# A change to a kernel

A Trainium2 kernel in Tile. Each change is traced through the code before it is run; then its result is given, and at the end why.

## The inputs

From the reference program:

~~~python
D_MODEL = 1024
BATCH = 1
SEQ = 1024
DEPTH = 2
GRID_W = 64
CTX_LEN = 256
N_FOURIER_GROUPS = 4
FOURIER_GROUP_DIM = D_MODEL // 8
FOURIER_WIDTH = N_FOURIER_GROUPS * FOURIER_GROUP_DIM
N_SGU_HEADS = 4
SGU_HEAD_DIM = D_MODEL // 8
SGU_WIDTH = N_SGU_HEADS * SGU_HEAD_DIM
CHUNK = 128
EVEN_IN_WIDTH = FOURIER_WIDTH + 2 * SGU_WIDTH
EVEN_OUT_WIDTH = FOURIER_WIDTH + SGU_WIDTH
NA_HEADS = 16
NA_HEAD_DIM = D_MODEL // NA_HEADS
WIN_H = 8
WIN_W = 16
D_FF = 2816
CONV_W = 3
N_MOD = 6
EPS = 1e-6
NEG_INF = -1e30
N_EVEN = (DEPTH + 1) // 2
N_ODD = DEPTH // 2
kernel_name = "hybrid_fourier_sgu_natten_dit"
_drawn_inputs = setup_inputs
def setup_inputs(seed: int = 0) -> dict:
    key = jax.random.key(seed)
    ks = jax.random.split(key, 24)
    nrm = jax.random.normal
    D = D_MODEL
    return {
        "x": nrm(ks[0], (BATCH, SEQ, D), jnp.float32),
        "c": nrm(ks[1], (BATCH, D), jnp.float32),
        "ctx": nrm(ks[2], (BATCH, CTX_LEN, D), jnp.float32),
        "c_ctx": nrm(ks[3], (D,), jnp.float32),
        "norm1_g": 1.0 + 0.1 * nrm(ks[4], (DEPTH, D), jnp.float32),
        "norm2_g": 1.0 + 0.1 * nrm(ks[5], (DEPTH, D), jnp.float32),
        "ada_w": 0.5 * D ** -0.5 * nrm(ks[6], (DEPTH, D, N_MOD * D), jnp.float32),
        "ada_b": 0.02 * nrm(ks[7], (DEPTH, N_MOD * D), jnp.float32),
        "even_w_in": D ** -0.5 * nrm(ks[8], (N_EVEN, D, EVEN_IN_WIDTH), jnp.float32),
        "even_w_s": CHUNK ** -0.5 * nrm(ks[9], (N_EVEN, N_SGU_HEADS, CHUNK, CHUNK), jnp.float32),
        "even_b_s": 1.0 + 0.1 * nrm(ks[10], (N_EVEN, N_SGU_HEADS, CHUNK), jnp.float32),
        "even_w_out": EVEN_OUT_WIDTH ** -0.5 * nrm(ks[11], (N_EVEN, EVEN_OUT_WIDTH, D), jnp.float32),
        "odd_w_qkv": D ** -0.5 * nrm(ks[12], (N_ODD, D, 3 * D), jnp.float32),
        "odd_q_g": 1.0 + 0.1 * nrm(ks[13], (N_ODD, NA_HEAD_DIM), jnp.float32),
        "odd_k_g": 1.0 + 0.1 * nrm(ks[14], (N_ODD, NA_HEAD_DIM), jnp.float32),
        "odd_rpb": 0.1 * nrm(ks[15], (N_ODD, NA_HEADS, 2 * WIN_H - 1, 2 * WIN_W - 1), jnp.float32),
        "odd_w_o": D ** -0.5 * nrm(ks[16], (N_ODD, D, D), jnp.float32),
        "ffn_w_up": D ** -0.5 * nrm(ks[17], (DEPTH, D, 2 * D_FF), jnp.float32),
        "ffn_conv_w": CONV_W ** -0.5 * nrm(ks[18], (DEPTH, CONV_W, D_FF), jnp.float32),
        "ffn_conv_b": 0.02 * nrm(ks[19], (DEPTH, D_FF), jnp.float32),
        "ffn_w_down": D_FF ** -0.5 * nrm(ks[20], (DEPTH, D_FF, D), jnp.float32),
    }
def setup_inputs(seed=0):
    import zlib
    import numpy as np
    out = dict(_drawn_inputs(seed))
    spreads = {}
    factors = {'ctx': 2.769,
     'even_b_s': 3.456,
     'odd_q_g': 8.0,
     'odd_k_g': 8.0,
     'odd_rpb': 29.066,
     'ffn_conv_b': 8.0}
    for name, (base, spread) in spreads.items():
        noise = np.random.default_rng([zlib.crc32(name.encode()), seed]).standard_normal(out[name].shape)
        drawn = base * np.exp(spread * noise) if base else spread * noise
        out[name] = __import__('jax').numpy.asarray(drawn.astype(out[name].dtype))
    for name, factor in factors.items():
        out[name] = (out[name] * factor).astype(out[name].dtype)
    return out
~~~

## The kernel

This version passes the check below. Parts that the changes do not touch are left out, as marked.

~~~python
import math
from contextlib import ExitStack
import concourse.bass as bass
import concourse.tile as tile
from concourse import mybir
from concourse.masks import make_identity
from concourse._compat import with_exitstack
F32 = mybir.dt.float32
F32R = mybir.dt.float32r
AF = mybir.ActivationFunctionType
ALU = mybir.AluOpType
PSUM = bass.MemoryType.PSUM
P = 128
D = 1024
KD = D // P
NL = 1024
NCX = 256
NMOD = 6
DFF = 2816
NF = DFF // P
HEADS = 16
HD = 64
NPAIR = HEADS // 2
EPS = 1e-6
GRID_W = 64
ROWS = 16
CB = 8
SPAR = 1
PASSES = ((0, 0), (0, 1), (1, 0))
def f32(ap):
    return ap.bitcast(F32)
class Net:
    def __init__(self, ctx, tc, a):
        self.ctx, self.tc, self.nc, self.a = ctx, tc, tc.nc, a
        self.uid = 0
    def nm(self, s):
        self.uid += 1
        return f"{s}_{self.uid}"
    def t(self, pool, shape, tag, dtype=F32, bufs=None):
        if bufs is None:
            bufs = self.psbufs.get(tag)
        kw = {} if bufs is None else {"bufs": bufs}
        return pool.tile(shape, dtype, tag=tag, name=self.nm(tag), **kw)
    def split(self, h, l, src):
        self.nc.scalar.activation(h, src, AF.Copy)
        self.nc.vector.tensor_tensor(l, src, f32(h), ALU.subtract)
    def weights(self, src):
        nc = self.nc
        raw = self.t(self.wpool, [P, KD, P], "wr", bufs=2)
        nc.sync.dma_start(raw, src.rearrange("(k p) n -> p k n", p=P))
        w = self.t(self.wpool, [P, 2, KD, P], "wh", F32R, bufs=2)
        self.split(w[:, 0], w[:, 1], raw)
        return lambda part, k: w[:, part, k, :]
    def ffn_weights(self, layer, pool, bufs):
        res = []
        for lo in (0, DFF):
            raw = self.t(self.wpool, [P, KD, P], "wr", bufs=2)
            self.nc.sync.dma_start(raw, self.a["ffn_w_up"][layer][:, lo:lo + P].rearrange("(k p) n -> p k n", p=P))
            ts = []
            for i in range(2):
                ts.append(self.t(pool, [P, 2, 4, P], "wd", F32R, bufs=bufs))
                self.split(ts[i][:, 0], ts[i][:, 1], raw[:, 4 * i:4 * i + 4])
            res.append(lambda part, k, ts=ts: ts[k // 4][:, part, k % 4, :])
        return res
    def proj(self, items, srcs, order=range(KD), by_block=False, hooks=None):
        nc = self.nc
        order = list(order)
        hooks = hooks or {}
        if by_block:
            for i, s in enumerate(srcs):
                some = [(w, outs[i:i + 1]) for w, outs in items if len(outs) > i]
                self.proj(some, [s], order, hooks=hooks if i == 0 else None)
            return
        for ki, k in enumerate(order):
            for w, outs in items:
                for pi, (wp, sp) in enumerate(PASSES):
                    for s, o in zip(srcs, outs):
                        nc.tensor.matmul(o, w(wp, k), s(k, sp),
                                         start=(ki == 0 and pi == 0),
                                         stop=(ki == len(order) - 1 and pi == 2))
            if ki in hooks:
                hooks[ki]()
    def mm3(self, out, l, r, first=True, last=True):
        nc = self.nc
        for i, (a, b) in enumerate(PASSES):
            nc.tensor.matmul(out, l[a], r[b], start=(first and i == 0), stop=(last and i == 2))
    def rows(self, sp):
        nc, a = self.nc, self.a
        cp = self.cpool
        self.ident = self.t(cp, [P, P], "ident")
        make_identity(nc, self.ident)
        self.sT = self.t(cp, [P, KD, 32], "sT")
        nc.gpsimd.memset(self.sT, 0.0)
        r1 = self.t(sp, [P, P], "r1")
        rows = [("c", a["c"].rearrange("b (k p) -> (b k) p", p=P)),
                ("cc", a["c_ctx"].rearrange("(k p) -> k p", p=P)),
                ("n1", a["norm1_g"].rearrange("l (k p) -> (l k) p", p=P)),
                ("n2", a["norm2_g"].rearrange("l (k p) -> (l k) p", p=P)),
                ("cb", a["ffn_conv_b"].rearrange("l (k p) -> (l k) p", p=P))]
        self.at = at = {}
        n = 0
        for i, (key, ap) in enumerate(rows):
            at[key] = n
            (nc.sync if i % 2 == 0 else nc.scalar).dma_start(r1[n:n + ap.shape[0], :], ap)
            n += ap.shape[0]
        r2 = self.t(sp, [P, P], "r2")
        nc.scalar.dma_start(r2[0:96, :], a["ada_b"].rearrange("l (k p) -> (l k) p", p=P))
        self.rws = [(r1, n), (r2, 96)]
    def setup(self, sp):
        nc, tc, a = self.nc, self.tc, self.a
        cp = self.cpool
        self.ones = self.t(cp, [P, P], "ones")
        nc.gpsimd.memset(self.ones, 1.0 / D)
        blk = self.t(sp, [P, P], "blkf")
        nc.gpsimd.memset(blk, 0.0)
        nc.gpsimd.memset(blk[0:HD, 0:HD], 1.0 / HD)
        nc.gpsimd.memset(blk[HD:P, HD:P], 1.0 / HD)
        self.blk = self.t(cp, [P, P], "blk", F32R)
        nc.vector.tensor_copy(self.blk, blk)
        self.eps = self.t(cp, [P, 1], "eps")
        nc.gpsimd.memset(self.eps, EPS)
        at = self.at
        r3 = self.t(sp, [P, P], "r3")
        nc.scalar.dma_start(r3[0:66, :], a["ffn_conv_w"][0].rearrange("w (k p) -> (w k) p", p=P))
        for i, g in enumerate(("odd_q_g", "odd_k_g")):
            nc.scalar.dma_start(r3[66 + i:67 + i, 0:HD], a[g])
            nc.scalar.dma_start(r3[66 + i:67 + i, HD:P], a[g])
        r4 = self.t(sp, [P, P], "r4")
        nc.scalar.dma_start(r4[0:66, :], a["ffn_conv_w"][1].rearrange("w (k p) -> (w k) p", p=P))
        self.rws += [(r3, 68), (r4, 66)]
        cols = []
        for r, m in self.rws:
            pt = self.t(self.ps, [P, 512], "pq")
            nc.tensor.transpose(pt[:, :m], r[:m, :], self.ident[:m, :m])
            c = self.t(cp, [P, m], f"cols{len(cols)}")
            nc.vector.tensor_copy(c, pt[:, :m])
            cols.append(c)
            if len(cols) == 1:
                nc.scalar.activation(self.sT[:, :, 0], c[:, 0:8], AF.Silu)
                nc.scalar.activation(self.sT[:, :, 1], c[:, 8:16], AF.Silu)
        k1, self.adab, c3, c4 = cols
        self.n1g = k1[:, at["n1"]:at["n1"] + 16]
        self.n2g = k1[:, at["n2"]:at["n2"] + 16]
        self.convb = k1[:, at["cb"]:at["cb"] + 44]
        self.convw = (c3[:, 0:66], c4[:, 0:66])
        self.kg = c3[:, 67:68]
        self.qg = self.t(cp, [P, 1], "qg")
        nc.vector.tensor_scalar(self.qg, c3[:, 66:67], -(HD ** -0.5), None, ALU.mult)
        self.mod = self.t(cp, [P, 2, 2, NMOD, KD], "mod")
        self.gs = self.t(cp, [P, 2, 2, 2, KD], "gs")
    def ada(self, layer, j, pool):
        nc, a = self.nc, self.a
        acc = self.t(self.ps, [P, 512], "pq")
        for k in range(KD):
            w = self.t(pool, [P, D], "adaw", bufs=3)
            nc.sync.dma_start(w, a["ada_w"][layer, k * P:(k + 1) * P, j * D:(j + 1) * D])
            for q in range(4):
                nc.tensor.matmul(acc[32 * q:32 * q + 32, 0:256], self.sT[:, k, :], w[:, 256 * q:256 * q + 256],
                                 start=(k == 0), stop=(k == KD - 1), tile_position=(0, 32 * q))
            yield
        m = self.t(self.cpool, [P, 256], "adam")
        nc.vector.tensor_copy(m, acc[:, 0:256])
        tr = self.t(self.ps, [P, 512], "pq")
        for b in range(2):
            nc.tensor.transpose(tr[:, b * P:(b + 1) * P], m[:, b * P:(b + 1) * P], self.ident)
        trv = tr[:, 0:256].rearrange("p (b q s) -> p s q b", b=2, q=4)
        bias = self.adab[:, layer * 48 + j * 8:layer * 48 + j * 8 + 8].rearrange("p (q b) -> p q b", b=2)
        for s in range(2):
            nc.vector.tensor_tensor(self.mod[:, layer, s, j, :].rearrange("p (q b) -> p q b", b=2),
                                    trv[:, s], bias, ALU.add)
        if j in (1, 4):
            n = 0 if j == 1 else 1
            g = (self.n1g if n == 0 else self.n2g)[:, layer * 8:layer * 8 + 8]
            for s in range(2):
                nc.vector.scalar_tensor_tensor(self.gs[:, layer, n, s, :], self.mod[:, layer, s, j, :], 1.0, g,
                                               ALU.add, ALU.mult)
        yield
    def spread(self, col, n):
        nc = self.nc
        pm = self.t(self.ps, [P, 512], "pq")
        for i in range(n):
            nc.tensor.matmul(pm[:, i * P:(i + 1) * P], col[:, i:i + 1].broadcast_to([P, P]), self.ident,
                             start=True, stop=True)
        return pm[:, :n * P]
    def colsum(self, x):
        n = x.shape[1] // P
        pm = self.t(self.ps, [P, 512], "pq")
        for i in range(n):
            self.nc.tensor.matmul(pm[:, i:i + 1], x[:, i * P:(i + 1) * P], self.ones[:, 0:1], start=True, stop=True)
        return pm[:, :n]
    def sq_add(self, k, acc, x, tmp):
        nc = self.nc
        nc.scalar.activation(acc if k == 0 else tmp, x, AF.Square)
        if 0 < k < KD - 1:
            nc.gpsimd.tensor_tensor(acc, acc, tmp, ALU.add)
    def presum(self, acc):
        pre = self.t(self.cpool, [P, 4], "pre", bufs=3)[:, :acc.shape[1] // P]
        self.nc.vector.tensor_copy(pre, self.colsum(acc))
        return pre
    def rstd_col(self, pre, last):
        nc = self.nc
        n = last.shape[1] // P
        col = self.t(self.cpool, [P, 4], "rcol", bufs=3)[:, :n]
        nc.vector.tensor_tensor(col, self.colsum(last), pre, ALU.add)
        nc.scalar.activation(col, col, AF.Sqrt, bias=self.eps)
        nc.vector.reciprocal(col, col)
        return col
    def rstd(self, pre, last, out):
        n = last.shape[1] // P
        self.nc.scalar.activation(out, self.spread(self.rstd_col(pre, last), n), AF.Copy)
    def finish(self, mats, srcs, blks, order, update, acc, tmps, norm):
        hooks = {}
        for i, ((c, st, xs, hs), src) in enumerate(zip(blks, srcs)):
            for e, w, outs in mats:
                self.proj([(w, [outs[i]])], [src], order, hooks=hooks)
                hooks = {}
                with self.tc.high_priority():
                    update(e, i, outs[i])
                    self.sq_add(e, acc[:, c], xs[e], tmps[e % 2][:, c])
            col = []
            def sums(c=c, col=col):
                with self.tc.high_priority():
                    col.append(self.rstd_col(self.presum(acc[:, c]), tmps[1][:, c]))
            def rest(i=i, c=c, col=col):
                with self.tc.high_priority():
                    self.nc.scalar.activation(acc[:, c], self.spread(col[0], col[0].shape[1]), AF.Copy)
                norm(i)
            hooks = {2: sums, 5: rest}
        return hooks
    def warm_sqrt(self):
        self.nc.scalar.activation(self.t(self.cpool, [P, 1], "warm"), self.eps, AF.Sqrt)
    def norm_block(self, xs, r, hs, layer, n, s, scratch):
# ... lines 233 to 236 left out
        ts = {}
        def scaled(k):
            ts[k] = scratch()[:, :w]
            nc.vector.scalar_tensor_tensor(ts[k], xs[k], gs[:, k:k + 1], r, ALU.mult, ALU.mult)
# ... lines 241 to 248 left out
    def norm_tiles(self, pool, T, bufs):
        a, b, c = (self.t(pool, [P, 2 * T], "act", F32R, bufs=bufs) for _ in range(3))
        ring = [c[:, i * 512:(i + 1) * 512] for i in range(2 * T // 512)]
        n = [0]
        def scratch():
            n[0] += 1
            return f32(ring[n[0] % len(ring)])
        return f32(a[:, 0:T]), (f32(a[:, T:]), f32(b[:, 0:T])), scratch
    def blocks(self, xl, xc, hl, hc):
        res = []
        for lo in (0, 512):
            c = slice(lo, lo + 512)
            res.append((c, 0, [x[:, c] for x in xl], hl and [[p[:, c] for p in h] for h in hl]))
        if xc is not None:
            res.append((slice(NL, NL + NCX), 1, xc, hc))
        return res
    def hl1(self, n=2):
        return [self.t(self.hpool, [P, NL], "hl", F32R) for _ in range(n)]
    def hc1(self, n=2):
        return [self.t(self.hcpool, [P, NCX], "hc", F32R, bufs=16) for _ in range(n)]
    def hl(self):
        return [self.hl1() for _ in range(KD)]
    def hc(self):
        return [self.hc1() for _ in range(KD)]
    def xl(self):
        return self.t(self.xpool, [P, NL], "xl")
    def xc(self):
        return self.t(self.xcpool, [P, NCX], "xc")
    def srcs(self, hl, hc=None):
        s = [lambda k, p: hl[k][p][:, 0:512], lambda k, p: hl[k][p][:, 512:1024]]
        return s + ([lambda k, p: hc[k][p]] if hc is not None else [])
    def ffn(self, layer, xl, xc, h, hc, pool, first, hooks, after=None, last=None):
# ... lines 281 to 283 left out
        T = NL + (NCX if both else 0)
        srcs = self.srcs(h, hc)
        acts, wds = {}, {}
        def segs(lat, cx):
            return [(lat, 0, NL)] + ([(cx, NL, NCX)] if both else [])
# ... lines 289 to 335 left out
        def down_mm(fs, d, blk):
            w = [wds[f][d // 4][:, :, d % 4] for f in fs]
            for i, f in enumerate(fs):
                for pi, (wp, sp) in enumerate(PASSES):
                    for o, lo, m in blk:
                        nc.tensor.matmul(o, w[i][:, wp, :], acts[f](sp, lo, m), start=(i == 0 and pi == 0),
                                         stop=(i == len(fs) - 1 and pi == 2))
# ... lines 343 to 361 left out
        def do_down_blocks(fs):
            for i, (c, s, xs, _) in enumerate(self.blocks(xl, xc, None, None)):
                for d in range(KD):
                    pd = self.t(self.ps, [P, NL], "ps")[:, :c.stop - c.start]
                    down_mm(fs, d, [(pd, c.start, c.stop - c.start)])
                    nc.vector.scalar_tensor_tensor(xs[d], pd, self.mod[:, layer, s, 5, d:d + 1], xs[d],
                                                   ALU.mult, ALU.add)
                    last(i, d)
            last(3, 1)
            last(3, 2)
# ... lines 372 to 387 left out
    def even(self, h, hc, ada, spill):
        nc, a, tc = self.nc, self.a, self.tc
        w_in = a["even_w_in"][0]
        G = 4
        srcs = self.srcs(h, hc)
        def filler():
            for _ in range(8):
                next(ada, None)
        def go(*cols):
            items, res = [], []
            for col in cols:
                pl = self.t(self.ps, [P, NL], "ps")
                pc = self.t(self.ps, [P, 512], "pq")
                items.append((self.weights(w_in[:, col * P:(col + 1) * P]),
                              [pl[:, 0:512], pl[:, 512:1024], pc[:, 0:NCX]]))
                res.append((pl, pc[:, 0:NCX]))
            self.proj(items, srcs, by_block=len(cols) > 1)
            return res
        ss = self.t(self.cpool, [P, G, 10], "ss")
        v = []
        with tc.tile_pool(name="sgu", bufs=1) as pool:
# ... lines 409 to 479 left out
        with tc.tile_pool(name="four", bufs=1) as pool:
# ... lines 481 to 528 left out
        def two(dtype):
            return self.t(opool, [P, 2, half], otag, dtype, **kw)
# ... lines 531 to 540 left out
        pm = self.t(self.ps, [P, 512], "pq")
# ... lines 542 to 546 left out
        st = [two(F32R), two(F32R)]
# ... lines 548 to 581 left out
    def headnorm(self, pk, n, g, pool):
        nc = self.nc
        sp = self.t(pool, [P, 2, n], f"hsp{n}", F32R, bufs=1)
# ... lines 585 to 588 left out
        def rest():
            pm = self.t(self.ps, [P, 512], "pq")[:, :n]
            for q in range(2):
                nc.tensor.matmul(pm, self.blk, sp[:, q], start=(q == 0), stop=(q == 1))
            nc.scalar.activation(r, pm, AF.Sqrt, bias=self.eps)
            nc.vector.reciprocal(r, r)
            nc.vector.scalar_tensor_tensor(r, pk, g, r, ALU.mult, ALU.mult)
            return r
        return rest
    def cols(self, ap):
        return ap.rearrange("p (r cb c) -> p cb r c", cb=CB, c=8)
    def percol(self, ap, lo):
        r0 = lo // GRID_W
        return ap.rearrange("p (cb r c) -> p cb r c", cb=CB, c=8)[:, :, r0:r0 + 8, :]
# ... lines 603 to 608 left out
            def latents(lo, norm):
                kn = norm()
                nc.scalar.activation(self.percol(o[:, 0, 0:NL], lo), self.cols(kn), AF.Copy)
                nc.vector.tensor_tensor(self.percol(o[:, 1, 0:NL], lo), self.cols(kn),
                                        self.percol(f32(o[:, 0, 0:NL]), lo), ALU.subtract)
                if lo == 512 and which == 0:
                    nc.sync.dma_start(self.qd[pr].rearrange("s p n -> p s n"), f32(o[:, :, 0:NL]))
            def context(norm):
                kn = norm()
                self.split(o[:, 0, NL:], o[:, 1, NL:], kn)
                nc.sync.dma_start(self.kd[pr].rearrange("s p n -> p s n"), f32(o))
# ... lines 620 to 644 left out
        def hooks():
            res = {i: f for i, f in zip((1, 3, 5) if len(todo) > 1 else (2,), todo[:3])}
            if len(todo) > 3:
                res[7] = lambda rest=todo[3:]: [f() for f in rest]
            return res
        todo = []
        for pr in range(NPAIR):
# ... lines 652 to 674 left out
        for c0 in range(0, 8, 2):
# ... lines 676 to 683 left out
    def att_begin(self, pool):
        nc, a = self.nc, self.a
        self.att0, self.att1 = pool, None
        self.bias = {}
        self.mi = self.t(pool, [P, 384], "maski")
        self.mr = self.t(pool, [P, P], "maskr")
        nc.sync.dma_start(self.mi, a["maski"])
        nc.sync.dma_start(self.mr, a["maskr"])
    def att_load(self, hd):
        nc = self.nc
        pr, e = hd // 2, hd % 2
        pool = (self.att0, self.att1)[e]
        sl = slice(e * HD, (e + 1) * HD)
        if hd < 2:
            self.bias[e] = self.t(pool, [P, 896 + 512], f"bias{e}")
            for lo in (384, 1152):
                nc.gpsimd.memset(self.bias[e][:, lo:lo + 256], 0.0)
        raw = self.t(self.att0, [P, ROWS, 3, 8], "braw")
        nc.sync.dma_start(raw.rearrange("p r k c -> p (r k c)"), self.bd[hd].rearrange("r c x -> (r c) x"))
        k = self.t(pool, [P, NL + NCX], f"k{e}", F32R)
        q = self.t(pool, [P, NL], f"q{e}", F32R)
        ql = self.t(pool, [HD, NL], f"ql{e}", F32R)
        v = self.t(pool, [P, 10, 2, HD], f"v{e}", F32R)
        for i in range(2):
            nc.sync.dma_start(f32(k[i * HD:(i + 1) * HD]), self.kd[pr, i, sl])
            nc.sync.dma_start(f32(q[i * HD:(i + 1) * HD]), self.qd[pr, 0, sl])
        nc.sync.dma_start(f32(ql), self.qd[pr, 1, sl])
        nc.sync.dma_start(f32(v).rearrange("p i s c -> p (i s c)"), self.vd[hd])
        b = self.bias[e]
        rk = raw.rearrange("p r k c -> p k r c")
        mi = self.mi.rearrange("p (k r c) -> p k r c", k=3, c=8)
        mr = self.mr.rearrange("p (r c) -> p r c", c=8).unsqueeze(1).broadcast_to([P, 2, ROWS, 8])
        for lo, n, k0, m in ((896, 2, 1, mr), (0, 3, 0, mi), (640, 2, 0, mr)):
            nc.gpsimd.tensor_tensor(b[:, lo:lo + n * P].rearrange("p (k r c) -> p k r c", k=n, c=8),
                                    rk[:, k0:k0 + n], m, ALU.add)
        return q, ql, k, v, b
    def attention(self, pool, first):
        nc = self.nc
        self.att1 = pool
        tiles, oo, of, st, ph, sums, todo, scaled = {0: first}, [], [], {}, {}, {}, [], []
        def keys(cb):
            loc = list(range(max(cb - 1, 0), min(cb + 2, CB)))
            return [8, 9] + loc if cb == CB - 1 else loc + [8, 9]
        def slots(cb):
            u = cb % 2
            ks = [cb + 1, cb - 1, cb] if u else [cb - 1, cb, cb + 1]
            return [k for k in ks if 0 <= k < CB] + [8, 9]
        def scores(hd, cb):
            if cb == 0 and hd + 1 < HEADS:
                tiles[hd + 1] = self.att_load(hd + 1)
            q, ql, k, v, b = tiles[hd]
            ks = keys(cb)
            s = self.t(self.ps, [P, NL], "st")
            c = slice(cb * P, (cb + 1) * P)
            if cb == CB - 1:
                runs = [(0, 8, 2), (256, cb - 1, 2)]
            else:
                n = len(ks) - 2
                runs = [(512 - n * P, ks[0], n), (512, 8, 2)]
            for lo, kt, n in runs:
                o = s[:, lo:lo + n * P]
                kc = slice(kt * P, (kt + n) * P)
                nc.tensor.matmul(o, q[:, c], k[:, kc], start=True, stop=False)
                nc.tensor.matmul(o, ql[:, c], k[0:HD, kc], start=False, stop=True)
            st[hd, cb] = s[:, runs[0][0]:runs[1][0] + runs[1][2] * P], b
            if todo and cb % 2 == SPAR:
                spread(s)
        def spread(s):
            pr, j, rb = todo.pop(0)
            for u in range(2):
                nc.tensor.transpose(s[:, 768 + u * P:768 + (u + 1) * P], rb[:, u], self.ident)
            scaled.append((pr, j, s))
        def biasmax(hd, cb):
            s, b = st[hd, cb]
            bo = 896 if cb == 0 else 384 if cb == CB - 1 else 0
            n = s.shape[1]
            t = self.t(pool, [P, 640], "t", bufs=3)
            m = self.t(pool, [P, 1], "m", bufs=4)
            nc.vector.tensor_tensor_reduce(out=t[:, :n], in0=s, in1=b[:, bo:bo + n], scale=1.0, scalar=3.0e38,
                                           op0=ALU.add, op1=ALU.min, accum_out=m)
            st[hd, cb] = t[:, :n], m
            scale()
        def expo(hd, cb):
            t, m = st[hd, cb]
            pr, e = hd // 2, hd % 2
            if e == 0 and cb == 0:
                sums[pr] = self.t(pool, [P, CB, 2], "sums", bufs=2)
            nc.scalar.activation(t, t, AF.Exp, bias=m, scale=-1.0, accum_out=sums[pr][:, cb, e:e + 1])
        def view(hd, cb):
            ks = slots(cb)
            return ph[hd, cb // 2][:, :, 5 - len(ks):, cb % 2], len(ks)
        def flip(hd, cb):
            t, _ = st[hd, cb]
            if cb % 2 == 0:
                ph[hd, cb // 2] = self.t(pool, [P, 2, 5, 2, P], "ph", F32R, bufs=2)
            tr = self.t(self.ps, [P, NL], "st")
            for i, kt in enumerate(slots(cb)):
                j = keys(cb).index(kt)
                nc.tensor.transpose(tr[:, i * P:(i + 1) * P], t[:, j * P:(j + 1) * P], self.ident)
            v, n = view(hd, cb)
            nc.scalar.activation(v[:, 0], tr[:, :n * P].rearrange("p (k q) -> p k q", q=P), AF.Copy)
            st[hd, cb] = tr, None
        def lows(hd, cb):
            tr, _ = st[hd, cb]
            v, n = view(hd, cb)
            nc.vector.tensor_tensor(v[:, 1], tr[:, :n * P].rearrange("p (k q) -> p k q", q=P), f32(v[:, 0]),
                                    ALU.subtract)
        def chunk(pr, j):
            return of[pr].rearrange("p (r cb c) -> p cb r c", cb=CB, c=8)[:, 2 * j:2 * j + 2]
        def values(hd, cb):
            if cb % 2 == 0:
                return
            tr = st.pop((hd, cb))[0]
            j = cb // 2
            p = ph.pop((hd, j))
            v = tiles[hd][3]
            pr, e = hd // 2, hd % 2
            if e == 0 and j == 0:
                oo.append(self.hl1())
                of.append(self.t(self.wpool, [P, NL], "wr", bufs=2))
            po = tr[:, 640:896]
            both = [(8, 3), (9, 4), (2 * j, 1), (2 * j + 1, 2)]
            one = [(kt, u) for u, kt in ((0, 2 * j - 1), (1, 2 * j + 2)) if 0 <= kt < CB]
            for n, (kt, i) in enumerate(both[:3]):
                nc.tensor.matmul(po, v[:, kt], p[:, 0, i], start=(n == 0), stop=False)
            for kt, u in one:
                o = po[:, u * P:(u + 1) * P]
                nc.tensor.matmul(o, v[:, kt], p[:, 0, 0, u], start=False, stop=False)
                nc.tensor.matmul(o[0:HD], v[:, kt, 0], p[:, 1, 0, u], start=False, stop=False)
            for kt, i in both:
                nc.tensor.matmul(po[0:HD], v[:, kt, 0], p[:, 1, i], start=False, stop=False)
            nc.tensor.matmul(po, v[:, both[3][0]], p[:, 0, both[3][1]], start=False, stop=True)
            low = self.t(pool, [P, 256], "low", bufs=1)
            nc.scalar.activation(low[HD:P], po[HD:P], AF.Copy)
            def four(ap):
                return ap.rearrange("p (u r c) -> p u r c", u=2, c=8)
            nc.vector.tensor_tensor(chunk(pr, j)[e * HD:(e + 1) * HD], four(po[0:HD]), four(low[HD:P]), ALU.add)
            if e == 1:
                rc = self.t(pool, [P, 2, 2], "rc", bufs=2)
                nc.vector.reciprocal(rc, sums[pr][:, 2 * j:2 * j + 2])
                rb = self.t(pool, [P, 2, P], "rb", bufs=1)
                nc.gpsimd.tensor_copy(rb.rearrange("p u (e c) -> p u e c", c=HD),
                                      rc.unsqueeze(3).broadcast_to([P, 2, 2, HD]))
                todo.append((pr, j, rb))
        def scale():
            if not scaled:
                return
            pr, j, s = scaled.pop()
            o = chunk(pr, j)
            nc.vector.tensor_tensor(o, o, s[:, 768:1024].rearrange("p (u r c) -> p u r c", u=2, c=8), ALU.mult)
            h = oo[pr][0].rearrange("p (r cb c) -> p cb r c", cb=CB, c=8)[:, 2 * j:2 * j + 2]
            nc.scalar.activation(h, o, AF.Copy)
            l = oo[pr][1].rearrange("p (r cb c) -> p cb r c", cb=CB, c=8)[:, 2 * j:2 * j + 2]
            nc.gpsimd.tensor_tensor(l, o, f32(h), ALU.subtract)
        units = [(hd, cb) for hd in range(HEADS) for cb in range(CB)]
        n = len(units)
        engines = mybir.EngineType
        stages = ((scores, 0), (flip, 2), (biasmax, 0), (expo, 0), (lows, 2), (values, 3))
        with self.tc.manual_schedule(engines={engines.PE, engines.DVE, engines.Activation}):
            for i in range(n + 3):
                for f, lag in stages:
                    if 0 <= i - lag < n:
                        f(*units[i - lag])
            while todo:
                spread(self.t(self.ps, [P, NL], "st"))
                scale()
        return oo
    def run(self, out):
        nc, tc, a = self.nc, self.tc, self.a
        dr = tc.dram_tile
        xd = dr([KD, P, NL + NCX], F32, name="xd")
        self.kd = dr([NPAIR, 2, P, NL + NCX], F32, name="kd")
        self.vd = dr([HEADS, P, 20 * HD], F32, name="vd")
        self.qd = dr([NPAIR, 2, P, NL], F32, name="qd")
        self.bd = dr([HEADS, ROWS, 8, 384], F32, name="bd")
        T = NL + NCX
        pool = tc.tile_pool
        self.psbufs = {"ps": 2, "pq": 4}
        self.cpool = self.ctx.enter_context(pool(name="cpool", bufs=1))
        self.wpool = self.ctx.enter_context(pool(name="wpool", bufs=2))
        self.hpool = self.ctx.enter_context(pool(name="hpool", bufs=16))
        with tc.using_default_side("right"):
# ... lines 866 to 871 left out
        mstack = ExitStack()
        mp = mstack.enter_context(pool(name="mix", bufs=1))
        with pool(name="psa", bufs=2, space=PSUM) as self.ps:
            xl, xc = [self.xl() for _ in range(KD)], [self.xc() for _ in range(KD)]
            a0 = ExitStack()
            acc = self.t(a0.enter_context(pool(name="acc0", bufs=1)), [P, T], "acc")
            with pool(name="start", bufs=1) as sp:
                xn = []
                ss = self.t(sp, [P, 10], "ssx")
                self.rows(sp)
                for i in range(10):
                    t = self.t(self.hpool, [P, D], "hl")
                    src = a["x"][0, i * P:(i + 1) * P, :] if i < 8 else a["ctx"][0, (i - 8) * P:(i - 7) * P, :]
                    (nc.scalar if i % 2 == 0 else nc.sync).dma_start(t, src)
                    xn.append(t)
                self.setup(sp)
                for i in range(10):
                    sq = self.t(self.hpool, [P, D], "hl")
                    nc.scalar.activation(sq, xn[i], AF.Square, accum_out=ss[:, i:i + 1])
                nc.scalar.activation(ss, ss, AF.Sqrt, bias=self.eps, scale=1.0 / D)
                nc.vector.reciprocal(ss, ss)
                for k in range(KD):
                    pt = self.t(self.ps, [P, NL], "ps")
                    pc = self.t(self.ps, [P, 512], "pq")
                    for i in range(10):
                        o = pt[:, i * P:(i + 1) * P] if i < 8 else pc[:, (i - 8) * P:(i - 7) * P]
                        nc.tensor.transpose(o, xn[i][:, k * P:(k + 1) * P], self.ident)
                    nc.vector.tensor_copy(xl[k], pt)
                    nc.vector.tensor_copy(xc[k], pc[:, 0:NCX])
                for lo, n in ((0, 4), (4, 4), (8, 2)):
                    nc.scalar.activation(acc[:, lo * P:(lo + n) * P], self.spread(ss[:, lo:lo + n], n), AF.Copy)
            with pool(name="n0", bufs=1) as npool:
                for j in (1, 0):
                    for _ in self.ada(0, j, mp):
                        pass
                h, hc = self.hl(), self.hc()
                for c, st, xs, hs in self.blocks(xl, xc, h, hc):
                    self.norm_block(xs, acc[:, c], hs, 0, 0, st, lambda: self.t(npool, [P, 512], "nt", bufs=16))
            def spill():
                for k in range(KD):
                    nc.sync.dma_start(xd[k, :, 0:NL], xl[k])
                    nc.sync.dma_start(xd[k, :, NL:], xc[k])
            a0.close()
            def rest():
                for layer, j in [(0, j) for j in (2, 3, 4, 5)] + [(1, j) for j in range(NMOD)]:
                    yield from self.ada(layer, j, mp)
            ada = rest()
            yl, yc = self.even(h, hc, ada, spill)
# ... lines 920 to 946 left out
                def update(e, i, out):
                    c, st, xs, hs = blks[i]
                    nc.vector.scalar_tensor_tensor(xs[e], out, self.mod[:, 0, st, 2, e:e + 1], xs[e],
                                                   ALU.mult, ALU.add)
# ... lines 951 to 961 left out
        self.psbufs = {"ps": 3, "pq": 2}
        with pool(name="psb", bufs=2, space=PSUM) as self.ps:
            state = {}
            def last(i, d):
# ... lines 966 to 972 left out
                def scratch():
                    state["n"] = (state["n"] + 1) % 4
                    return state["nt"][:, state["n"] * 512:(state["n"] + 1) * 512]
                blks = self.blocks(xl, xc, state["h"], state["hc"])
                if i < 3:
                    c, st, xs, hs = blks[i]
                    acc = state["acc"][:, c]
                    tmp = state["nt"][:, 2048:2560] if d == KD - 1 else state["tmp"][:, d % 2 * 512:]
                    self.sq_add(d, acc, xs[d], tmp[:, :acc.shape[1]])
                if i > 0 and 0 < d < 3:
                    c, st, xs, hs = blks[i - 1]
                    acc = state["acc"][:, c]
                    if d == 1:
                        state["pre"] = self.presum(acc)
                    else:
                        self.rstd(state["pre"], state["nt"][:, 2048:2048 + acc.shape[1]], acc)
                        if i == 3:
                            for c, st, xs, hs in blks:
                                self.norm_block(xs, state["acc"][:, c], hs, 1, 0, st, scratch)
            self.ffn(0, xl, xc, h, hc, fp, first, hooks, last=last)
            h, hc = state["h"], state["hc"]
            fstack.close()
            xcstack.close()
            att = ExitStack()
            with tc.using_default_side("right"):
                self.att_begin(att.enter_context(pool(name="att0", bufs=1)))
            first = []
            def ready(pr):
                if pr == 1:
                    first.append(self.att_load(0))
            with pool(name="qkv", bufs=1) as kp:
                self.qkv(h, hc, kp, ready)
        cstack.close()
        self.psbufs = {"st": 4}
        with pool(name="att", bufs=1) as ap, pool(name="psc", bufs=2, space=PSUM) as self.ps:
            o = self.attention(ap, first[0])
        att.close()
        self.psbufs = {"ps": 3, "pq": 2}
        with pool(name="psd", bufs=2, space=PSUM) as self.ps:
            with pool(name="ffn1", bufs=1) as fp:
                acc, tmps, scratch = self.norm_tiles(fp, NL, 4)
                self.warm_sqrt()
                items = []
                for d in range(KD):
# ... lines 1017 to 1022 left out
                    if final:
                        first = self.ffn_weights(1, fp, 6)
                        h = self.hl()
                    blks = self.blocks(xl, None, final and h, None)
                    def update(e, i, out):
                        xs = blks[i][2]
                        nc.vector.scalar_tensor_tensor(xs[e], out, self.mod[:, 1, 0, 2, e:e + 1], xs[e],
                                                       ALU.mult, ALU.add)
                    if final:
                        hooks = self.finish(
# ... lines 1033 to 1035 left out
                    self.proj([items[0][1:]], self.srcs(o))
                    for i, (c, st, xs, hs) in enumerate(blks):
                        update(d, i, items[0][2][i])
                        self.sq_add(d, acc[:, c], xs[d], tmps[d % 2][:, c])
                    items = []
                def emit(d):
                    pt = self.t(self.ps, [P, NL], "ps")
                    for i in range(8):
                        nc.tensor.transpose(pt[:, i * P:(i + 1) * P], xl[d][:, i * P:(i + 1) * P], self.ident)
                    ot = self.t(fp, [P, NL], "g", bufs=2)
                    nc.scalar.activation(ot, pt, AF.Copy)
                    nc.sync.dma_start(out[0].rearrange("(i p) n -> p i n", p=P)[:, :, d * P:(d + 1) * P],
                                      ot.rearrange("p (i n) -> p i n", n=P))
                self.ffn(1, xl, None, h, None, fp, first, hooks, after=emit)
@with_exitstack
def hybrid_backbone_kernel(ctx: ExitStack, tc: tile.TileContext, args, out):
    Net(ctx, tc, args).run(out)
# ... lines 1053 to 1055 left out
    ph = 2 * np.pi * np.outer(c, c) / P
# ... lines 1057 to 1059 left out
    ph = 2 * np.pi * (np.outer(l, l) % NL) / NL
    dftl = np.concatenate([np.cos(ph), np.sin(ph)], 1)
    l = np.arange(P)
    ph = 2 * np.pi * (np.outer(l, l) % NCX) / NCX
# ... lines 1064 to 1068 left out
    kt, rk, ck = np.arange(3)[None, :, None, None], np.arange(16)[None, None, :, None], np.arange(8)[None, None, None, :]
    r0 = np.clip(rq - 4, 0, 8)
    rows = (rk >= r0) & (rk < r0 + 8)
# ... lines 1072 to 1078 left out
_INS = ['x', 'c', 'ctx', 'c_ctx', 'norm1_g', 'norm2_g', 'ada_w', 'ada_b', 'even_w_in', 'even_w_s', 'even_b_s',
        'even_w_out', 'odd_w_qkv', 'odd_q_g', 'odd_k_g', 'odd_rpb', 'odd_w_o', 'ffn_w_up', 'ffn_conv_w',
        'ffn_conv_b', 'ffn_w_down']
_OUTS = [((1, 1024, 1024), 'float32')]
def kernel(**inputs):
# ... lines 1084 to 1090 left out
    for name, a in [(n, _np.ascontiguousarray(inputs[n])) for n in _INS] + list(_constants().items()):
        arrays[f"in_{name}_dram"] = a
        args[name] = nc.dram_tensor(f"in_{name}_dram", a.shape, _mybir.dt.from_np(a.dtype), kind="ExternalInput").ap()
    outs = []
    for i, (shape, dtype) in enumerate(_OUTS):
        dt = _mybir.dt.from_np(_np.dtype(dtype))
        outs.append(nc.dram_tensor(f"out_{i}_dram", shape, dt, kind="ExternalOutput").ap())
# ... lines 1098 to 1102 left out
~~~

## The check

Each version is built for the chip and then run in the instruction-level simulator with its race detector on. The run must end, and the outputs must be finite and agree with the reference within bounds. A version can fail by a data race, a semaphore race, a deadlock, NaN or inf, wrong values, a read of memory that it has not written, or a refusal by the build. The simulator fills memory that was never written with NaN and refuses most reads of bytes that still belong to an earlier tile. Tile gives a tile its slot at its first write; tiles of one tag take their slots in the order in which the code first writes them, while other ready work may be reordered; a deadlock over slots is found when the kernel is built. The race detector takes semaphore waits and drains, with what follows from them, as order. Queue order serves between TensorE's matmuls and transposes, except in the row-tile case below; on another engine it does not order a compute instruction's write after an earlier compute instruction's read, whatever the distance. It also counts as data races, when nothing orders them, two engines on one PSUM bank and 32-partition quadrant, reads included; two matmuls from different row tiles of one tiling mode into one bank and quadrant; and two Pool instructions in which different Q7 cores both read or both write the same 16 partitions, the cores being counted from each operand's start partition. A wait on an engine's compute instruction covers its earlier compute instructions. Most reads of SBUF or PSUM bytes last written under another tensor's name are refused, padding included.

## Change 1, to the kernel above

~~~diff
--- before.py
+++ after.py
@@ -25,7 +25,6 @@
 GRID_W = 64
 ROWS = 16
 CB = 8
-SPAR = 1
 PASSES = ((0, 0), (0, 1), (1, 0))
 def f32(ap):
     return ap.bitcast(F32)
@@ -84,12 +83,12 @@
         nc = self.nc
         for i, (a, b) in enumerate(PASSES):
             nc.tensor.matmul(out, l[a], r[b], start=(first and i == 0), stop=(last and i == 2))
-    def rows(self, sp):
+    def rows(self, sp, mp):
         nc, a = self.nc, self.a
         cp = self.cpool
         self.ident = self.t(cp, [P, P], "ident")
         make_identity(nc, self.ident)
-        self.sT = self.t(cp, [P, KD, 32], "sT")
+        self.sT = self.t(mp, [P, KD, 32], "sT")
         nc.gpsimd.memset(self.sT, 0.0)
         r1 = self.t(sp, [P, P], "r1")
         rows = [("c", a["c"].rearrange("b (k p) -> (b k) p", p=P)),
@@ -109,7 +108,7 @@
     def setup(self, sp):
         nc, tc, a = self.nc, self.tc, self.a
         cp = self.cpool
-        self.ones = self.t(cp, [P, P], "ones")
+        self.ones = self.t(cp, [P, 1], "ones")
         nc.gpsimd.memset(self.ones, 1.0 / D)
         blk = self.t(sp, [P, P], "blkf")
         nc.gpsimd.memset(blk, 0.0)
@@ -158,7 +157,7 @@
                 nc.tensor.matmul(acc[32 * q:32 * q + 32, 0:256], self.sT[:, k, :], w[:, 256 * q:256 * q + 256],
                                  start=(k == 0), stop=(k == KD - 1), tile_position=(0, 32 * q))
             yield
-        m = self.t(self.cpool, [P, 256], "adam")
+        m = self.t(pool, [P, 256], "adam", bufs=1)
         nc.vector.tensor_copy(m, acc[:, 0:256])
         tr = self.t(self.ps, [P, 512], "pq")
         for b in range(2):
@@ -186,7 +185,7 @@
         n = x.shape[1] // P
         pm = self.t(self.ps, [P, 512], "pq")
         for i in range(n):
-            self.nc.tensor.matmul(pm[:, i:i + 1], x[:, i * P:(i + 1) * P], self.ones[:, 0:1], start=True, stop=True)
+            self.nc.tensor.matmul(pm[:, i:i + 1], x[:, i * P:(i + 1) * P], self.ones, start=True, stop=True)
         return pm[:, :n]
     def sq_add(self, k, acc, x, tmp):
         nc = self.nc
@@ -720,7 +719,8 @@
     def attention(self, pool, first):
         nc = self.nc
         self.att1 = pool
-        tiles, oo, of, st, ph, sums, todo, scaled = {0: first}, [], [], {}, {}, {}, [], []
+        tiles, st, ph, sums = {0: first}, {}, {}, {}
+        oo, of, todo, wide, scaled, done, first_scores = [], [], [], [], [], [], []
         def keys(cb):
             loc = list(range(max(cb - 1, 0), min(cb + 2, CB)))
             return [8, 9] + loc if cb == CB - 1 else loc + [8, 9]
@@ -729,7 +729,7 @@
             ks = [cb + 1, cb - 1, cb] if u else [cb - 1, cb, cb + 1]
             return [k for k in ks if 0 <= k < CB] + [8, 9]
         def scores(hd, cb):
-            if cb == 0 and hd + 1 < HEADS:
+            if cb == 2 and hd + 1 < HEADS:
                 tiles[hd + 1] = self.att_load(hd + 1)
             q, ql, k, v, b = tiles[hd]
             ks = keys(cb)
@@ -746,62 +746,54 @@
                 nc.tensor.matmul(o, q[:, c], k[:, kc], start=True, stop=False)
                 nc.tensor.matmul(o, ql[:, c], k[0:HD, kc], start=False, stop=True)
             st[hd, cb] = s[:, runs[0][0]:runs[1][0] + runs[1][2] * P], b
-            if todo and cb % 2 == SPAR:
-                spread(s)
-        def spread(s):
-            pr, j, rb = todo.pop(0)
-            for u in range(2):
-                nc.tensor.transpose(s[:, 768 + u * P:768 + (u + 1) * P], rb[:, u], self.ident)
-            scaled.append((pr, j, s))
+            if cb % 2 == 0:
+                first_scores[:] = [s]
         def biasmax(hd, cb):
             s, b = st[hd, cb]
             bo = 896 if cb == 0 else 384 if cb == CB - 1 else 0
             n = s.shape[1]
-            t = self.t(pool, [P, 640], "t", bufs=3)
+            t = self.t(pool, [P, 640], "t", bufs=4)
             m = self.t(pool, [P, 1], "m", bufs=4)
             nc.vector.tensor_tensor_reduce(out=t[:, :n], in0=s, in1=b[:, bo:bo + n], scale=1.0, scalar=3.0e38,
                                            op0=ALU.add, op1=ALU.min, accum_out=m)
             st[hd, cb] = t[:, :n], m
-            scale()
         def expo(hd, cb):
             t, m = st[hd, cb]
             pr, e = hd // 2, hd % 2
             if e == 0 and cb == 0:
                 sums[pr] = self.t(pool, [P, CB, 2], "sums", bufs=2)
             nc.scalar.activation(t, t, AF.Exp, bias=m, scale=-1.0, accum_out=sums[pr][:, cb, e:e + 1])
-        def view(hd, cb):
-            ks = slots(cb)
-            return ph[hd, cb // 2][:, :, 5 - len(ks):, cb % 2], len(ks)
         def flip(hd, cb):
             t, _ = st[hd, cb]
-            if cb % 2 == 0:
-                ph[hd, cb // 2] = self.t(pool, [P, 2, 5, 2, P], "ph", F32R, bufs=2)
-            tr = self.t(self.ps, [P, NL], "st")
+            j, u = cb // 2, cb % 2
+            if u == 0:
+                ph[hd, j] = self.t(pool, [P, 2, 5, 2, P], "ph", F32R, bufs=2), self.t(self.ps, [P, 512], "tx")
+            tl, tx = self.t(self.ps, [P, 512], "tl"), ph[hd, j][1]
             for i, kt in enumerate(slots(cb)):
-                j = keys(cb).index(kt)
-                nc.tensor.transpose(tr[:, i * P:(i + 1) * P], t[:, j * P:(j + 1) * P], self.ident)
-            v, n = view(hd, cb)
-            nc.scalar.activation(v[:, 0], tr[:, :n * P].rearrange("p (k q) -> p k q", q=P), AF.Copy)
-            st[hd, cb] = tr, None
-        def lows(hd, cb):
-            tr, _ = st[hd, cb]
-            v, n = view(hd, cb)
-            nc.vector.tensor_tensor(v[:, 1], tr[:, :n * P].rearrange("p (k q) -> p k q", q=P), f32(v[:, 0]),
-                                    ALU.subtract)
-        def chunk(pr, j):
-            return of[pr].rearrange("p (r cb c) -> p cb r c", cb=CB, c=8)[:, 2 * j:2 * j + 2]
-        def values(hd, cb):
-            if cb % 2 == 0:
-                return
-            tr = st.pop((hd, cb))[0]
-            j = cb // 2
-            p = ph.pop((hd, j))
+                src = t[:, keys(cb).index(kt) * P:(keys(cb).index(kt) + 1) * P]
+                o = tl[:, i * P:(i + 1) * P] if kt < 8 else tx[:, (2 * (kt - 8) + u) * P:(2 * (kt - 8) + u + 1) * P]
+                nc.tensor.transpose(o, src, self.ident)
+            n = len(slots(cb)) - 2
+            st[hd, cb] = tl[:, :n * P].rearrange("p (k q) -> p k q", q=P), ph[hd, j][0][:, :, 3 - n:3, u]
+        def high(hd, cb):
+            tl, v = st[hd, cb]
+            nc.scalar.activation(v[:, 0], tl, AF.Copy)
+        def low(hd, cb):
+            tl, v = st.pop((hd, cb))
+            nc.vector.tensor_tensor(v[:, 1], tl, f32(v[:, 0]), ALU.subtract)
+        def xparts(hd, j):
+            p, tx = ph[hd, j]
+            return [p[:, q, 3:5].rearrange("p k u q -> p (k u q)") for q in range(2)], tx
+        def highx(hd, j):
+            v, tx = xparts(hd, j)
+            nc.scalar.activation(v[0], tx, AF.Copy)
+        def lowx(hd, j):
+            v, tx = xparts(hd, j)
+            nc.vector.tensor_tensor(v[1], tx, f32(v[0]), ALU.subtract)
+        def values(hd, j):
+            p = ph.pop((hd, j))[0]
             v = tiles[hd][3]
-            pr, e = hd // 2, hd % 2
-            if e == 0 and j == 0:
-                oo.append(self.hl1())
-                of.append(self.t(self.wpool, [P, NL], "wr", bufs=2))
-            po = tr[:, 640:896]
+            po = self.t(self.ps, [P, 512], "po")[:, 0:256]
             both = [(8, 3), (9, 4), (2 * j, 1), (2 * j + 1, 2)]
             one = [(kt, u) for u, kt in ((0, 2 * j - 1), (1, 2 * j + 2)) if 0 <= kt < CB]
             for n, (kt, i) in enumerate(both[:3]):
@@ -813,40 +805,80 @@
             for kt, i in both:
                 nc.tensor.matmul(po[0:HD], v[:, kt, 0], p[:, 1, i], start=False, stop=False)
             nc.tensor.matmul(po, v[:, both[3][0]], p[:, 0, both[3][1]], start=False, stop=True)
-            low = self.t(pool, [P, 256], "low", bufs=1)
-            nc.scalar.activation(low[HD:P], po[HD:P], AF.Copy)
-            def four(ap):
-                return ap.rearrange("p (u r c) -> p u r c", u=2, c=8)
-            nc.vector.tensor_tensor(chunk(pr, j)[e * HD:(e + 1) * HD], four(po[0:HD]), four(low[HD:P]), ALU.add)
+            st[hd, j, "o"] = po
+        def upper(hd, j):
+            po = st[hd, j, "o"]
+            lo = self.t(pool, [P, 256], "low", bufs=1)
+            nc.scalar.activation(lo[HD:P], po[HD:P], AF.Copy)
+            st[hd, j, "o"] = po, lo
+        def four(ap):
+            return ap.rearrange("p (u r c) -> p u r c", u=2, c=8)
+        def chunk(t, j):
+            return t.rearrange("p (r cb c) -> p cb r c", cb=CB, c=8)[:, 2 * j:2 * j + 2]
+        def add(hd, j):
+            po, lo = st.pop((hd, j, "o"))
+            pr, e = hd // 2, hd % 2
+            if e == 0 and j == 0:
+                oo.append(self.hl1())
+                of.append(self.t(self.wpool, [P, NL], "wr", bufs=2))
+            nc.vector.tensor_tensor(chunk(of[pr], j)[e * HD:(e + 1) * HD], four(po[0:HD]), four(lo[HD:P]), ALU.add)
             if e == 1:
-                rc = self.t(pool, [P, 2, 2], "rc", bufs=2)
+                rc = self.t(pool, [P, 2, 2], "rc", bufs=4)
                 nc.vector.reciprocal(rc, sums[pr][:, 2 * j:2 * j + 2])
-                rb = self.t(pool, [P, 2, P], "rb", bufs=1)
-                nc.gpsimd.tensor_copy(rb.rearrange("p u (e c) -> p u e c", c=HD),
-                                      rc.unsqueeze(3).broadcast_to([P, 2, 2, HD]))
-                todo.append((pr, j, rb))
+                todo.append((pr, j, rc))
+        def widen():
+            pr, j, rc = todo.pop(0)
+            rb = self.t(pool, [P, 2, P], "rb", bufs=1)
+            nc.gpsimd.tensor_copy(rb.rearrange("p u (e c) -> p u e c", c=HD),
+                                  rc.unsqueeze(3).broadcast_to([P, 2, 2, HD]))
+            wide.append((pr, j, rb))
+        def spread(s):
+            pr, j, rb = wide.pop()
+            for u in range(2):
+                nc.tensor.transpose(s[:, 768 + u * P:768 + (u + 1) * P], rb[:, u], self.ident)
+            scaled.append((pr, j, s))
         def scale():
-            if not scaled:
-                return
             pr, j, s = scaled.pop()
-            o = chunk(pr, j)
-            nc.vector.tensor_tensor(o, o, s[:, 768:1024].rearrange("p (u r c) -> p u r c", u=2, c=8), ALU.mult)
-            h = oo[pr][0].rearrange("p (r cb c) -> p cb r c", cb=CB, c=8)[:, 2 * j:2 * j + 2]
+            o = chunk(of[pr], j)
+            nc.vector.tensor_tensor(o, o, four(s[:, 768:1024]), ALU.mult)
+            done.append((pr, j))
+        def split():
+            pr, j = done.pop()
+            o, h, l = (chunk(t, j) for t in (of[pr], oo[pr][0], oo[pr][1]))
             nc.scalar.activation(h, o, AF.Copy)
-            l = oo[pr][1].rearrange("p (r cb c) -> p cb r c", cb=CB, c=8)[:, 2 * j:2 * j + 2]
             nc.gpsimd.tensor_tensor(l, o, f32(h), ALU.subtract)
-        units = [(hd, cb) for hd in range(HEADS) for cb in range(CB)]
-        n = len(units)
+        order = (('S0', 0), ('w1', 3), ('H0', 1), ('L1', 4), ('R0', 0), ('F0', 2), ('T1', 1), ('E0', 1), ('F1', 2), ('A1', 4), ('T0', 0), ('c0', 2), ('S1', 0), ('X1', 2), ('V1', 3), ('M0', 0), ('w0', 2), ('c1', 2), ('E1', 1), ('Y1', 2))
+        unit = dict(S=scores, T=biasmax, E=expo, F=flip, c=high, w=low)
+        pair = dict(X=highx, Y=lowx, V=values, L=upper, A=add)
+        pairs = [(hd, j) for hd in range(HEADS) for j in range(CB // 2)]
+        n = len(pairs)
         engines = mybir.EngineType
-        stages = ((scores, 0), (flip, 2), (biasmax, 0), (expo, 0), (lows, 2), (values, 3))
         with self.tc.manual_schedule(engines={engines.PE, engines.DVE, engines.Activation}):
-            for i in range(n + 3):
-                for f, lag in stages:
-                    if 0 <= i - lag < n:
-                        f(*units[i - lag])
-            while todo:
+            for i in range(n + max(lag for _, lag in order)):
+                if i % 2 == 1 and todo and not wide:
+                    widen()
+                for f, lag in order:
+                    if f[0] == "R":
+                        if i < n and wide and i % 2 == 0:
+                            spread(first_scores[0])
+                    elif f[0] == "M":
+                        if scaled:
+                            scale()
+                    elif f[0] == "H":
+                        if done:
+                            split()
+                    elif 0 <= i - lag < n:
+                        hd, j = pairs[i - lag]
+                        if f[0] in unit:
+                            unit[f[0]](hd, 2 * j + int(f[1]))
+                        else:
+                            pair[f[0]](hd, j)
+            while todo or wide:
+                if not wide:
+                    widen()
                 spread(self.t(self.ps, [P, NL], "st"))
                 scale()
+                split()
         return oo
     def run(self, out):
         nc, tc, a = self.nc, self.tc, self.a
@@ -878,7 +910,7 @@
             with pool(name="start", bufs=1) as sp:
                 xn = []
                 ss = self.t(sp, [P, 10], "ssx")
-                self.rows(sp)
+                self.rows(sp, mp)
                 for i in range(10):
                     t = self.t(self.hpool, [P, D], "hl")
                     src = a["x"][0, i * P:(i + 1) * P, :] if i < 8 else a["ctx"][0, (i - 8) * P:(i - 7) * P, :]
@@ -1003,7 +1035,7 @@
             with pool(name="qkv", bufs=1) as kp:
                 self.qkv(h, hc, kp, ready)
         cstack.close()
-        self.psbufs = {"st": 4}
+        self.psbufs = {"st": 2, "tl": 2, "tx": 1, "po": 1}
         with pool(name="att", bufs=1) as ap, pool(name="psc", bufs=2, space=PSUM) as self.ps:
             o = self.attention(ap, first[0])
         att.close()
~~~

### Trace

1. Hunks in order.
- `SPAR` goes.
- `rows(sp, mp)`: `sT` moves from `cpool` to `mp`. `ones` becomes `[P, 1]`. `adam` moves to the pool passed to `ada`. `colsum` takes `self.ones` whole.
- `attention`: the load moves to `cb == 2`. `t` gets 4 buffers, `rc` 4. `flip` writes `tl` (locals) and the shared `tx` (tiles 8, 9). `po` becomes its own PSUM tile. high/low, highx/lowx, upper/add, spread/scale/split are separate stages driven by `order`; `widen` is called by the loop ahead of them.
- `rows` is called with `mp`. `psbufs` becomes st 2, tl 2, tx 1, po 1.

2. `sT`, `adam`, `ones`. `mp` is entered before the `start` pool, so the memset and both Silu writes find it open. Every shown `ada` call passes `mp`, which also holds `adaw`, so `sT` is read only while `mp` is needed anyway. The 32-column `sT` is still memset in full. The shown use of `ones` is a one-column rhs, and `[P, 1]` is the same operand. Uses of `ones` or `SPAR` in left-out lines cannot be seen.

3. PSUM size. `st` is 4 KiB, two banks, times 2 = 4; `tl` 2; `tx` 1; `po` 1. That is eight banks.

4. SBUF during attention, bytes per partition, rounding small tiles up to 32:
- cpool, shown tags, about 3872
- wpool 2·4096 + 2·8192 = 24576
- hpool 65536
- eight `xl` 32768
- att0: 1536+512+5632+1536+5120+4096+4096+5120 = 27648
- att: head-1 tiles 24064, `t` 10240, `m` 128, `sums` 128, `ph` 20480, `low` 1024, `rc` 128, `rb` 1024 = 57216

The sum is 211616 against about 208 KiB, leaving about 1,200. Against the passing version, growth is 2560+64 and saving is 1024+1024+480, net +96. Left-out cpool tags may add a little; the total fits on what is printed.

5. Stage order for pair p. S0, T0, S1 run at i=p. T1, E0, E1 run at p+1. F0, F1, c0, X1, w0, c1, Y1 run at p+2. w1, V1 run at p+3. L1, A1 run at p+4. Each producer must precede its consumer:
- T1 stands ahead of S1 in the list but has lag 1, so it reads the previous S1.
- At p+2, F0 < c0 < w0, F1 < X1 < Y1, and F1 < c1.
- w1 at p+3 stands before V1.
- E1 at the end of p+1 precedes F1 at p+2.

No stage reads a dictionary entry before it is set. The `st` key `(hd, j, "o")` does not collide with `(hd, cb)`.

6. Slots of `st`. First writes go S0(0), S1(0), S0(1), S1(1). S0(1) needs S0(0) freed by T0(0) and M0, both at i=0. S1(1) needs S1(0) freed by T1(0), which at i=1 stands before S1. PE, DVE and ACT keep code order, and no stage waits on a later one here.

7. Slots of `t`. First writes: T0(0); T1(0), T0(1); T1(1), T0(2); T1(2), T0(3). The fifth, T0(2) at i=2, needs F0(0), which stands before T0 in that trip. The sixth, T1(2) at i=3, needs F1(0) from i=2. With 4 buffers there is no cycle. `m` is freed by the earlier exponentials.

8. `tl`, `tx`, `po`, `ph`, `low`.
- F0(1) at i=3 needs w0(0), done at 2. F1(1) needs w1(0), second in trip 3, ahead of F0.
- `tx`: F0(1) needs Y1(0), last in trip 2.
- `po`: V(p+1) at p+4 comes after A1(p) at p+4.
- `ph`: c0(2) at i=4 needs V(0) at 3.
- `low`: L(p+1) comes after A(p).

9. Is the indexing still right? `slots` puts locals first, so `tl` gets indices 0..n-1, at most 384 columns. `3 - n:3` equals the old `5 - len(ks)` start, restricted to locals. cb=0 gives [0,1] at 1,2; cb=7 gives [6,7] at 1,2; cb=3 gives [4,2,3] at 0..2. `tx` column block 2(kt−8)+u matches `p[:, q, 3:5]` flattened as (k u q). `values` reads index 0 only where `one` names it. Everything read is written.

10. Accumulation and bank use. The `po` group starts on the full 256 columns and 128 partitions, then accumulates alone in its bank. The Trainium skill's PSUM page says `first_mm` clears only its own bank, so transposes elsewhere leave it alone. `spread` transposes into columns 768:1024 of an even-cb score tile, whose scores end at 767 and whose groups are closed. T0 follows R0 in the code on the same bank, and Tile orders same-bank accesses of two engines within a tensor. ACT reading `po[HD:P]` and DVE reading `po[0:HD]` are ordered through `lo`.

11. The load. Bias tiles persist from hd<2 and are rewritten in place, so code order decides. `att_load(hd+1)` now runs at i=4hd+1. The last bias reader of hd−1 is T1 of pair 4hd−1, at i=4hd. With `cb == 0` it would stand after the rewrite; `if cb == 2` closes it. `v{e}` of hd−1 is still read by V at 4hd+2, after the load's code. That is a new tile whose DMA waits for the release; PE reaches V without needing the new `v`, and S0(hd+1) at 4hd+4 needs only q, ql, k. No cycle.

12. Normalisation. For pr=0, A1 with e=1 falls at i=8..11. Widen falls at 9, 11, 13, 15, spread and scale at 10, 12, 14, 16, split at 11, 13, 15, 17. `rc` holds at most 4. `rb` is rewritten only after the previous spread. `of[2]` is first written at i=20, after split 17 of `of[0]`. `sums[2]` is first written at 17, after its last reader at 11.

13. Tail. n=64, trips 0..67. Widen at 63 makes pr 6, j 3 wide, and R at 64 is barred by `i < n`. Widen stays barred by `not wide`. `todo` collects the four of pr 7, exactly four `rc`. The final loop spreads, scales and splits all five. `of[6]` and `of[7]` fit two buffers. `scaled` and `done` are empty on entry. The fresh `st` tile is read only at 768:1024, which it wrote.

14. Operands. A1 has one PSUM and one SBUF input, so the two-SBUF-input quadrant rule is not met. Pool touches only `rc`, `rb`, `of`, `oo` and bias, all SBUF, all over 128 partitions.

15. Weighing: nothing failing was found. The riskiest new access is the in-place bias rewrite while T1 lags, closed by `if cb == 2 and hd + 1 < HEADS`. Residual risk lies in the space margin of about 1,200 bytes and in unseen uses of `ones`. The forecast is a pass.

Verdict before the run: it passes the check (chance of passing: 88 in 100).

### Result

The version passed the check.

## Why change 1 passed

A near version deadlocked:

~~~text
DeadlockException: Deadlock detected!
Tile wr_2325_16570 (needed by I-16571, InstDMACopy from kernel.py::49) is waiting for a slot of tag 'wr' of pool 'wpool' (bufs=2); all of that tag's slots are held by wr_2134_15742, wr_2247_16217.
Tile rb_2299_16457 (needed by I-16458, InstTensorCopy from kernel.py::832) is waiting for a slot of tag 'rb' of pool 'att' (bufs=1); all of that tag's slots are held by rb_2277_16358.
If the tiles on a line above must be live at the same time, raise bufs= for their tag or give some of them another tag.
  line 1130, in kernel: with _tile.TileContext(nc) as tc:
~~~

From that version to this one:

~~~diff
--- before.py
+++ after.py
@@ -730,5 +730,5 @@
             return [k for k in ks if 0 <= k < CB] + [8, 9]
         def scores(hd, cb):
-            if cb == 0 and hd + 1 < HEADS:
+            if cb == 2 and hd + 1 < HEADS:
                 tiles[hd + 1] = self.att_load(hd + 1)
             q, ql, k, v, b = tiles[hd]
@@ -856,5 +856,5 @@
         with self.tc.manual_schedule(engines={engines.PE, engines.DVE, engines.Activation}):
             for i in range(n + max(lag for _, lag in order)):
-                if i % 2 == 1 and todo:
+                if i % 2 == 1 and todo and not wide:
                     widen()
                 for f, lag in order:
~~~

The tail is the tightest place. With `n` = 64, the last four `add` calls with `e == 1` (pairs 60 to 63) run at trips 64 to 67. `widen` at trip 63 takes the last item of `pr` 6, and `spread` at trip 64 is barred by `i < n`, so that `rb` stays unread in `wide`.

The near version tested only `todo`. It would widen again at trips 65 and 67 while `rb` has `bufs=1`. The final loop's `wide.pop()` takes the newest entry first, and PE is under `manual_schedule`. The new `rb` therefore waits for the old one's transposes, which stand behind the new one's own transposes.

The message shows this: `rb_2299` waits and `rb_2277` holds the only slot. Counting `self.t` calls from the trip-63 widen gives 12 names in trip 63, 9 in trip 64, and then the next `rb`, a distance of 22, exactly 2299 − 2277. The `wr` line is likely a consequence: a later weights load (its DMA is at `kernel.py::49`) waits for `of[6]` and `of[7]`, whose last chunks (one of `of[6]`, all four of `of[7]`) are scaled only in the final loop, behind the cycle.

`if i % 2 == 1 and todo and not wide` keeps one `rb` outstanding, and the final loop's `if not wide` does the same. The other line that differs, `cb == 2`, moves the next head's load, with its in-place bias rewrite, behind T1's last read of that bias tile (step 11); the message names no tile of that load. The rule, that a new tile needs a released slot, comes from the check and the message.

On a chip. No chip run of this version is shown, and a pass in the simulator leaves that open.

The trace in hindsight. The forecast was right. Step 13 decided it: it found `R` barred at trip 64, `widen` barred by `not wide`, and five items left for the final loop, which recounts correctly (one of `pr` 6, four of `pr` 7). It did not say that a second `rb` would close a cycle through `wide.pop()`.

Step 14 is false in "Pool touches only `rc`, `rb`, `of`, `oo` and bias". The `nc.gpsimd.tensor_tensor` in `att_load` also reads `raw`, `self.mi` and `self.mr`, all in SBUF.

Step 2 rested on unseen uses of `ones` and `SPAR`, and step 4 on possible unseen `cpool` tags. The pass settles those doubts for the build and the simulator.

To carry over. When a software pipeline hands a `bufs=1` tile through a list, run the drain trips by hand: check that the producer is barred while an entry is unconsumed, above all where the consumer has a bound such as `i < n` and the list is popped from its newest end.
